# A change to a kernel

A Trainium2 kernel in Tile. Each change is traced through the code before it is run; then its result is given, and at the end why.

## The inputs

From the reference program:

~~~python
D_MODEL = 1024
BATCH = 1
SEQ = 512
DEPTH = 1
CHUNK = 64
EPS = 1e-6
A_HEADS = 8
A_DK = 128
A_DV = 256
CONV_W = 4
B_HEADS = 4
B_DK = 256
B_DV = 512
ROPE_BASE = 10000.0
D_FF = 4 * D_MODEL
A_QK = A_HEADS * A_DK
A_V = A_HEADS * A_DV
B_QK = B_HEADS * B_DK
B_V = B_HEADS * B_DV
IN_SIZES = (A_QK, A_QK, A_V, A_V, A_HEADS, A_HEADS, B_QK, B_QK, B_V, B_V, D_MODEL, D_MODEL)
D_IN = sum(IN_SIZES)
GRID_W = 64
HEAD_DIM = 64
NA_HEADS = 8
NA_KH_MAX = 8
NA_KW = 16
NA_QBLK = 16
NA_BAND = 2 * NA_KW
NA_W = NA_HEADS * HEAD_DIM
GQA_HEADS = 8
GQA_KV_HEADS = 2
GQA_QBLK = 128
ROPE_THETA = 10000.0
GQA_Q_W = GQA_HEADS * HEAD_DIM
GQA_KV_W = GQA_KV_HEADS * HEAD_DIM
MEM_TOKENS = 256
MEM_HEADS = 4
MEM_HEAD_DIM = 128
MEM_W = MEM_HEADS * MEM_HEAD_DIM
N_BRANCH = 3
BRANCH_WIDTH = 512
GATE_W = N_BRANCH * D_MODEL
IN_W = 3 * NA_W + GQA_Q_W + 2 * GQA_KV_W + MEM_W + GATE_W
N_EXPERTS = 16
EC_CAPACITY_FACTOR = 2
D_FF_EXPERT = 1024
LN_EPS = 1e-5
RMS_EPS = 1e-6
NEG_INF = -1e30
def setup_inputs(seed=0):
    out = dict(first_inputs(seed))
    for name, value in second_inputs(seed + 1).items():
        if name != "x":
            out[name + "_2"] = value
    return out
def setup_inputs(seed=0):
    import zlib
    import numpy as np
    out = dict(_drawn_inputs(seed))
    spreads = {}
    factors = {'b_gate_2': 8.0,
     'na_rpb_2': 8.0,
     'gqa_q_gain_2': 8.0,
     'gqa_k_gain_2': 8.0,
     'ln2_b_2': 2.75}
    for name, (base, spread) in spreads.items():
        noise = np.random.default_rng([zlib.crc32(name.encode()), seed]).standard_normal(out[name].shape)
        drawn = base * np.exp(spread * noise) if base else spread * noise
        out[name] = __import__('jax').numpy.asarray(drawn.astype(out[name].dtype))
    for name, factor in factors.items():
        out[name] = (out[name] * factor).astype(out[name].dtype)
    return out
~~~

## The kernel

This version passes the check below. Parts that the changes do not touch are left out, as marked.

~~~python
import math
from contextlib import ExitStack
from itertools import chain, islice as take
import numpy as np
import concourse.bass as bass
import concourse.tile as tile
from concourse import bacc, bass_utils, mybir
F32 = mybir.dt.float32
F32R = mybir.dt.float32r
I32 = mybir.dt.int32
U32 = mybir.dt.uint32
AF = mybir.ActivationFunctionType
OP = mybir.AluOpType
AX = mybir.AxisListType
PSUM = bass.MemoryType.PSUM
P = 128
D = 1024
T = 512
# ... lines 19 to 22 left out
CAP = 64
# ... lines 24 to 28 left out
def units_o(w, kb=2):
# ... lines 30 to 36 left out
def shape_constants():
# ... lines 38 to 41 left out
    c["ident"] = np.eye(P, dtype=f)
# ... lines 43 to 63 left out
    c["flip"] = np.concatenate([np.eye(64, dtype=f)[::-1]] * 2, 1)
# ... lines 65 to 137 left out
class Builder:
# ... lines 139 to 148 left out
    def unit(self, src, pool=None, bufs=None):
# ... lines 150 to 164 left out
        (nc.vector if self.units > self.SPL else nc.gpsimd).tensor_tensor(lo, raw, hi.bitcast(F32), OP.subtract)
# ... lines 166 to 168 left out
        mm(ps, a[0], b[0], start=start, stop=False)
        mm(ps, a[0], b[1], start=False, stop=False)
        mm(ps, a[1], b[0], start=False, stop=stop)
# ... lines 172 to 174 left out
    def proj_t(self, srcs, x, n=T):
        ps = self.pp.tile([P, T], F32, name="mm", tag="mm")[:, :n]
        for g, src in enumerate(srcs):
            hi, lo = self.unit(src)
            for k in range(8):
                s = slice(k * P, k * P + P)
# ... lines 181 to 186 left out
    def proj_o(self, srcs, x, k0=0, kb=2, nt=4, last=True):
        n = 1024 // kb
        ps = [self.pp.tile([P, T], F32, name="mm", tag="mm")[:, :n] for _ in range(nt)]
        for g, src in enumerate(srcs):
            hi, lo = self.unit(src)
            for tb in range(nt):
                for k in range(kb):
                    s = slice(k * n, k * n + n)
# ... lines 195 to 198 left out
    def rsqrt(self, src, n):
        nc = self.nc
        v = nc.vector
        i0 = self.sm.tile([P, n], I32, name="rsi", tag="rsi")
        y = self.sm.tile([P, n], F32, name="rsy", tag="rsy")
        a = self.sm.tile([P, n], F32, name="rsa", tag="rsa")
        v.tensor_scalar(i0, src.bitcast(I32), 1, None, op0=OP.logical_shift_right)
        v.tensor_scalar(y.bitcast(I32), i0, -1.0, float(0x5F3759DF), op0=OP.mult, op1=OP.add)
        if n == 1:
            half = self.sm.tile([P, 1], F32, name="rsh", tag="rsh")
# ... lines 209 to 217 left out
    def split(self, hi, lo, full):
        self.nc.scalar.copy(hi, full)
        self.nc.vector.tensor_tensor(lo, full, hi.bitcast(F32), OP.subtract)
    def rows_rstd(self, x, n, eps, mean):
        nc = self.nc
        ss = self.sm.tile([P, 4], F32, name="ss", tag="ss")
        for tb in range(4):
# ... lines 225 to 228 left out
    def layer1(self):
# ... lines 230 to 232 left out
        with tc.tile_pool(name="l1c", bufs=1, reuse_waits="tile") as cp:
            xn = cp.tile([P, 8, T], F32R, name="xnhi"), cp.tile([P, 8, T], F32R, name="xnlo")
            with tc.tile_pool(name="xin", bufs=1, side="right", reuse_waits="tile") as xp:
# ... lines 236 to 240 left out
                for tb in (0, 2):
                    ss = self.sm.tile([P, 2], F32, name="ssx", tag="ssx")
# ... lines 243 to 260 left out
            with tc.tile_pool(name="oan", bufs=1, reuse_waits="tile") as op:
# ... lines 262 to 267 left out
            ob = self.spooled(brb.enter_context(
                tc.tile_pool(name="brb2", bufs=1, side="right", reuse_waits="tile")), ob_d, 12, near)
# ... lines 270 to 274 left out
        self.late = ExitStack()
        def late(name):
            return self.late.enter_context(
                tc.tile_pool(name=name, bufs=1, side="right", reuse_waits="tile"))
        with tc.tile_pool(name="l1m", bufs=1, reuse_waits="tile") as cp:
            mg = cp.tile([P, 8, T], F32R, name="mghi"), cp.tile([P, 8, T], F32R, name="mglo")
            def merge_in(i, ps):
# ... lines 282 to 290 left out
                v.scalar_tensor_tensor(mg[1][:, i], ya, 0.5, mg[0][:, i].bitcast(F32),
                                       op0=OP.mult, op1=OP.subtract)
# ... lines 293 to 296 left out
            lp = late("late1")
# ... lines 298 to 303 left out
            lp = late("late2")
            self.x2t = lp.tile([P, 8, T], F32R, name="x2hi"), lp.tile([P, 8, T], F32R, name="x2lo")
            self.mlp(x1, mg)
    def branch_a(self, xn, oa_d, near, ya_d, side):
        w = self.d["w_bra"]
        with self.tc.tile_pool(name="bra", bufs=1, reuse_waits="tile") as bp:
# ... lines 310 to 345 left out
    def row(self, pool, i, eng=None):
        t = pool.tile([P, D], F32, name="row%d" % i, tag="row%d" % i)
        (eng or self.nc.scalar).dma_start(t, self.d["n_rows"][i:i + 1, :].to_broadcast([P, D]))
        return t
    def sumsq(self, acc, parts):
        nc = self.nc
        s = self.sm.tile([P, len(parts)], F32, name="sq_p", tag="sq_p")
# ... lines 353 to 359 left out
    def rstd(self, parts, n, eps):
        nc = self.nc
        s = self.sm.tile([P, 1], F32, name="rst", tag="rst")
# ... lines 363 to 365 left out
    def rows_to_cols(self, x, tb, dst):
        nc = self.nc
        ts = slice(tb * P, tb * P + P)
        for b in range(0, 8, 4):
            ps = self.pp.tile([P, T], F32, name="tp", tag="g").rearrange("p (b c) -> p b c", b=4)
            for j in range(4):
                nc.tensor.transpose(ps[:, j], x[:, (b + j) * P:(b + j) * P + P], self.ident)
            nc.scalar.copy(dst[0][:, b:b + 4, ts], ps)
            nc.vector.tensor_tensor(dst[1][:, b:b + 4, ts], ps, dst[0][:, b:b + 4, ts].bitcast(F32),
                                    OP.subtract)
    def resident(self, srcs, pool, bufs):
        return [self.unit(s, pool, bufs) for s in srcs]
    def out_tb(self, units, x, tb, n=512):
        ps = self.pp.tile([P, T], F32, name="mm", tag="mm")
        m = 2 * len(units)
        for kk in range(m):
            hi, lo = units[kk // 2]
            s = slice(kk % 2 * 512, kk % 2 * 512 + 512)
            self.mm3(ps, self.tok(x, kk, tb), (hi[:, s], lo[:, s]), kk == 0, kk == m - 1)
        return ps
    def mix1(self, mg, x1):
        nc, d = self.nc, self.d
        v = nc.vector
        with self.tc.tile_pool(name="mix", bufs=1, reuse_waits="tile") as mp:
            w = [self.resident([d["w_o"][c, g] for g in range(4)], mp, 8) for c in range(2)]
            post, pre = self.row(mp, 0), self.row(mp, 6)
            mem = mp.tile([P, 8, 256], F32R, name="memhi"), mp.tile([P, 8, 256], F32R, name="memlo")
# ... lines 393 to 395 left out
            for tb in range(4):
                ps = [self.out_tb(w[c], mg, tb) for c in range(2)]
                r = self.rstd(ps, float(D), EPS)
                for c in range(2):
                    s = slice(c * T, c * T + T)
# ... lines 401 to 404 left out
                t = mp.tile([P, D], F32, name="hrow", tag="hrow", bufs=1)
# ... lines 406 to 411 left out
    def mlp(self, x1, hn):
        tc, nc, d = self.tc, self.nc, self.d
        v, act = nc.vector, nc.scalar
        with tc.tile_pool(name="mlp", bufs=1, reuse_waits="tile") as mp:
            ah, al = self.x2t
            acc = mp.tile([P, 4, D], F32, name="acc")
            post = self.row(mp, 1)
            for f in range(4):
# ... lines 420 to 428 left out
                for c in range(2):
                    s = slice(c * T, c * T + T)
                    srcs = [d["w_dn"][c, f * 4 + g] for g in range(4)]
                    if f == 3 and c == 1:
                        w = self.resident(srcs, mp, 4)
# ... lines 434 to 451 left out
    def retention(self, xn, ncols, ob_d, near, zb_d, side, cp):
        tc, nc, d = self.tc, self.nc, self.d
        with tc.tile_pool(name="ret", bufs=1, reuse_waits="tile") as rp:
# ... lines 455 to 469 left out
    def ret_proj(self, h, xn, cur, rp, rope):
# ... lines 471 to 473 left out
        for n, base in (("q", 0), ("k", 8)):
# ... lines 475 to 479 left out
            for i, (c1, c2, op) in enumerate(((cos, sin, OP.subtract), (sin, cos, OP.add))):
# ... lines 481 to 487 left out
        ps = self.proj_o([self.d["w_vb"][h, g] for g in range(4)], xn)
        for tb in range(4):
            self.nc.scalar.copy(self.rv[h][:, tb], ps[tb])
        yield
    def ret_head(self, h, cur, ob_d, near, zb_d, rp, nbh):
        nc, pp = self.nc, self.pp
# ... lines 494 to 518 left out
        for j in range(4):
            ps = pp.tile([P, T], F32, name="rp", tag="g")
            for i in range(j + 1):
                c0 = (j - i) * P
                self.mm3(ps, [c[:, c0:c0 + P] for c in pt[i]], [c[:, i] for c in vs], i == 0, i == j)
# ... lines 524 to 529 left out
        for b in range(4):
            ps = pp.tile([P, T], F32, name="rt_p", tag="g")
            for j in range(4):
                pe.transpose(ps[:, j * P:j * P + P], o[:, j, b * P:b * P + P], self.ident)
# ... lines 534 to 547 left out
    def gdn(self, xn, ncols, oa_d, near, side):
        tc, nc, d, pp = self.tc, self.nc, self.d, self.pp
        v, act, pe = nc.vector, nc.scalar, nc.tensor
        NT = 4
        with tc.tile_pool(name="gdn", bufs=1, reuse_waits="tile") as gp:
            adt = gp.tile([P, 16], F32, name="adt")
            act.dma_start(adt, d["adt"].to_broadcast([P, 16]))
# ... lines 555 to 578 left out
            for tb in range(NT):
                pe.transpose(bd[:, tb * 16:tb * 16 + 16], bds[:, tb * P:tb * P + P], self.ident[:16, :16])
            bdv = bd[:, :64].rearrange("p (t c) -> p c t", t=NT)
            def sm(name):
                return gp.tile([P, 8, NT], F32, name=name)
            beta, g, t0, t1, t2 = sm("beta"), sm("g"), sm("t0"), sm("t1"), sm("t2")
            act.activation(beta, bdv[:, 0:8], AF.Tanh, scale=0.5)
            v.tensor_scalar(beta, beta, 0.5, 0.5, op0=OP.mult, op1=OP.add)
            v.tensor_tensor(t0, bdv[:, 8:16], adt[:, 8:16].unsqueeze(2).to_broadcast([P, 8, NT]), OP.add)
            ea = gp.tile([P, 8], F32, name="ea")
            act.activation(ea, adt[:, 0:8], AF.Exp)
            v.scalar_tensor_tensor(t1, t0, -1.0, t0, op0=OP.mult, op1=OP.max)
            act.activation(t1, t1, AF.Exp, scale=-1.0)
            v.tensor_scalar(t2, t1, 1.0, None, op0=OP.add)
            act.activation(g, t2, AF.Ln)
            v.scalar_tensor_tensor(t1, t2, 1.0, t1, op0=OP.subtract, op1=OP.subtract)
            v.reciprocal(t2, t2)
            v.tensor_tensor(t1, t1, t2, OP.mult)
            v.tensor_tensor(g, g, t1, OP.subtract)
            v.scalar_tensor_tensor(g, t0, 0.0, g, op0=OP.max, op1=OP.add)
            v.tensor_scalar(ea, ea, -1.0, None, op0=OP.mult)
            v.tensor_tensor(g, g, ea.unsqueeze(2).to_broadcast([P, 8, NT]), OP.mult)
# ... lines 601 to 610 left out
            gc, egc, egl, ld = sm("gc"), sm("egc"), sm("egl"), sm("ld")
            fl = "p h t -> p (h t)"
            v.tensor_copy(gc.rearrange(fl), gps[:, 0:32])
            act.activation(egc, gc, AF.Exp)
            v.tensor_tensor(egl.rearrange(fl), gps[:, 32:64], gc.rearrange(fl), OP.subtract)
            act.activation(egl, egl, AF.Exp)
            act.activation(ld.rearrange(fl), gps[:, 32:64], AF.Exp)
# ... lines 618 to 661 left out
    def conv_silu(self, ps, cwb, out, bufs=2):
# ... lines 663 to 665 left out
        act.activation(y, ps, AF.Copy, scale=cwb[:, 3:4])
# ... lines 667 to 674 left out
    def gdn_head(self, h, cur, oa_d, near, gp, cw, nah, dmask, lev, eye, ones, beta, gc, egc, egl, ld,
                 g_d, l_d, t_d):
        nc, pp = self.nc, self.pp
        v, act, pe = nc.vector, nc.scalar, nc.tensor
        NT = 4
        dk = 128
        ident = self.ident
        def tl(name, shape, bufs=1):
# ... lines 683 to 685 left out
        def bc(col, n):
            return col.unsqueeze(2).to_broadcast([P, NT, n])
# ... lines 688 to 690 left out
        nc.gpsimd.dma_start(gb.rearrange("p t c -> p (t c)"), g_d[h:h + 1].to_broadcast([P, T]))
        kps = ps4("kps")
        for tb in range(NT):
            pe.transpose(kps[:, tb], k[:, tb * P:tb * P + P], ident)
        ss = self.sm.tile([P, 8], F32, name="ss8", tag="ss8")
        for tb in range(NT):
# ... lines 697 to 701 left out
        for tb in range(NT):
# ... lines 703 to 715 left out
        act.activation(eg, gb, AF.Exp)
        dt = tl("dt", [P, NT, P])
        for tb in range(NT):
            v.scalar_tensor_tensor(dt[:, tb], gb[:, tb], gc[:, h, tb:tb + 1], dmask,
                                   op0=OP.subtract, op1=OP.add)
        act.activation(dt, dt, AF.Exp)
        lt = tl("lt", [P, NT, P])
        at = tl("at", [P, NT, P], 2)
        for tb in range(NT):
            if tb % 2 == 0:
                kk = pp.tile([P, T], F32, name="kk", tag="g").rearrange("p (t a c) -> p t a c", t=2, a=2)
            ts = slice(tb * P, tb * P + P)
            pe.matmul(kk[:, tb % 2], k[:, ts], kq[:, :, ts], start=True, stop=True)
            v.scalar_tensor_tensor(lt[:, tb], kk[:, tb % 2, 0], rb[:, tb:tb + 1], dt[:, tb],
# ... lines 730 to 735 left out
        act.dma_start(self.whole(ld_), lt)
# ... lines 737 to 747 left out
        for e in range(2):
            vps = ps4("vps")
            for tb in range(NT):
                pe.transpose(vps[:, tb], vv[:, e, tb * P:tb * P + P], ident)
# ... lines 752 to 754 left out
        for j in range(15):
            n = 15 - j
            m = m16[:, :n * (j + 1)].rearrange("p (a b) -> p a b", a=n)
            v.tensor_tensor(m, l16[:, j, j + 1:].unsqueeze(2).to_broadcast([32, n, j + 1]),
                            t16[:, j, :j + 1].unsqueeze(1).to_broadcast([32, n, j + 1]), OP.mult)
            v.tensor_tensor(t16[:, j + 1:, :j + 1], t16[:, j + 1:, :j + 1], m, OP.subtract)
# ... lines 761 to 767 left out
        for tb in range(NT):
            pe.transpose(tps[:, tb], tm[:, tb], ident)
        tt = tl("tt", [P, NT, P], 2)
        act.copy(tt, tps)
        for i in range(3):
            xp = ps4("xp")
            for tb in range(NT):
                pe.matmul(xp[:, tb], lt[:, tb], tm[:, tb], start=True, stop=True)
            xs = tl("xs", [P, NT, P], 1)
            v.tensor_tensor(xs, xp, lev[:, i].unsqueeze(1).to_broadcast([P, NT, P]), OP.mult)
# ... lines 778 to 784 left out
            if i < 2:
                yp = ps4("yp")
                for tb in range(NT):
                    pe.transpose(yp[:, tb], tt[:, tb], ident)
# ... lines 789 to 792 left out
        for tb in range(NT):
# ... lines 794 to 799 left out
        for tb in range(1, NT):
# ... lines 801 to 809 left out
        for tb in range(NT):
# ... lines 811 to 817 left out
            if tb < 3:
                ps2 = pp.tile([P, T], F32, name="ps2", tag="g")[:, :256]
                pe.matmul(ps2, kd[:, tb], vn, start=True, stop=True)
                S2 = tl("S", [P, 2 * P], 2)
                if tb == 0:
                    act.copy(S2, ps2)
                else:
                    v.scalar_tensor_tensor(S2, S, ld[:, h, tb:tb + 1], ps2, op0=OP.mult, op1=OP.add)
# ... lines 826 to 831 left out
        ss = self.sm.tile([P, 4], F32, name="ss", tag="ss")
        for tb in range(NT):
# ... lines 834 to 840 left out
        for tb in range(NT):
            v.tensor_scalar(on[:, tb], on[:, tb], ss[:, tb:tb + 1], None, op0=OP.mult)
        yield
        for e in range(2):
            ops = ps4("ops")
            for tb in range(NT):
                pe.transpose(ops[:, tb], on[:, tb, e * P:e * P + P], ident)
# ... lines 848 to 852 left out
    def layer2(self):
        tc, nc, d = self.tc, self.nc, self.d
        v = nc.vector
        with tc.tile_pool(name="l2", bufs=1, reuse_waits="tile") as cp:
# ... lines 857 to 864 left out
            with tc.tile_pool(name="yt", bufs=1, reuse_waits="tile") as bp:
# ... lines 866 to 868 left out
                self.late.close()
# ... lines 870 to 874 left out
                mp = self.late.enter_context(
                    tc.tile_pool(name="mg2", bufs=1, side="right", reuse_waits="tile"))
                mg = tuple(zip(*[[mp.tile([P, 8, P], F32R, name="mg%s%d" % (c, tb)) for c in "hl"]
# ... lines 878 to 881 left out
        with self.late:
            self.mix2(mg)
    def right(self, name):
        return self.keep.enter_context(self.tc.tile_pool(name=name, bufs=1, side="right", reuse_waits="tile"))
    def attention(self, yt, gates):
# ... lines 887 to 889 left out
        with tc.tile_pool(name="att", bufs=1, reuse_waits="tile") as ap:
            self.ap = ap
            cur = {}
            with tc.tile_pool(name="na", bufs=1, reuse_waits="tile") as self.np:
# ... lines 894 to 897 left out
            with tc.tile_pool(name="gqa", bufs=1, reuse_waits="tile") as self.np:
# ... lines 899 to 907 left out
        ps = self.proj_o([d["v_v"][0, g] for g in range(4)], x)
        for tb in range(4):
# ... lines 910 to 925 left out
    def softmax_tail(self, p, sums, n):
        nc = self.nc
        r = self.sm.tile([P, n], F32, name="smr%d" % n, tag="smr%d" % n)
        nc.vector.reciprocal(r, sums)
        for i in range(n):
            nc.vector.tensor_scalar(p[:, i], p[:, i], r[:, i:i + 1], None, op0=OP.mult)
    def out_rows(self, y_d, blk, ps, view=None):
# ... lines 933 to 938 left out
    def na_heads(self, j, cur, yt):
        nc, pp, ap = self.nc, self.pp, self.ap
# ... lines 941 to 944 left out
        for o in range(2):
            h = 2 * j + o
            rows = slice(o * 64, o * 64 + 64)
# ... lines 948 to 950 left out
            mx = self.sm.tile([P, 4], F32, name="nmx", tag="nmx")
            sums = self.sm.tile([P, 4], F32, name="nsum", tag="nsum")
            for cb in range(4):
# ... lines 954 to 956 left out
                pe.matmul(ps[:, cb % 2].rearrange("p (r c) -> p r c", r=8),
                          q4[rows, cb * P:cb * P + P], k4[rows, :, band:band + 32],
# ... lines 959 to 962 left out
            for cb in range(4):
                act.activation(p[:, cb], p[:, cb], AF.Exp, bias=mx[:, cb:cb + 1],
                               accum_out=sums[:, cb:cb + 1])
            yield
            self.softmax_tail(p, sums, 4)
            yield
            pt = self.np.tile([P, 2, T], F32, name="npt", tag="npt", bufs=2)
            for hf in range(2):
                tp = pp.tile([P, T], F32, name="ntp", tag="g")
                for cb in range(4):
                    pe.transpose(tp[:, cb * P:cb * P + P], p[:, cb, hf * P:hf * P + P], self.ident)
                act.copy(pt[:, hf], tp)
            yield
            for cb in range(4):
                for hf in range(2):
                    pe.matmul(pv[rows, cb * P:cb * P + P], cur["nv"][:, cb * 2 + hf, h * 64:h * 64 + 64],
# ... lines 979 to 981 left out
    def gqa_proj(self, x, cur):
# ... lines 983 to 989 left out
        nc.gpsimd.dma_start(gain.rearrange("p a b -> p (a b)"), d["gains"].to_broadcast([P, 640]))
        v.tensor_scalar(gain[:, 0:8], gain[:, 0:8], 0.125, None, op0=OP.mult)
        axial = self.load(np_, "axial", [P, 4, 64], eng=nc.gpsimd)
        ps = self.proj_o([d["v_gq"][0, g] for g in range(4)], x)
        for tb in range(4):
            act.copy(raw[:, tb, 0:8], ps[tb].rearrange("p (a b) -> p a b", a=8))
        yield
        ps = self.proj_o([d["v_gkv"][0, g] for g in range(2)], x, kb=4)
        for tb in range(4):
# ... lines 999 to 1002 left out
        for tb in range(4):
# ... lines 1004 to 1006 left out
            v.tensor_reduce(ms[:, tb * 10:tb * 10 + 10], j, AX.X, OP.add)
# ... lines 1008 to 1010 left out
        for tb in range(4):
            t = raw[:, tb]
            v.tensor_tensor(t, t, r[:, tb * 10:tb * 10 + 10].unsqueeze(2).to_broadcast([P, 10, 64]), OP.mult)
# ... lines 1014 to 1016 left out
            c = axial[:, tb, 0:32].unsqueeze(1).to_broadcast([P, 10, 32])
            s = axial[:, tb, 32:64].unsqueeze(1).to_broadcast([P, 10, 32])
# ... lines 1019 to 1023 left out
            nc.gpsimd.tensor_tensor(x1, m[0], m[1], OP.subtract)
# ... lines 1025 to 1028 left out
            v.tensor_tensor(ql, t[:, 0:8], qh.bitcast(F32), OP.subtract)
            k2 = t[:, 8:10].unsqueeze(2).to_broadcast([P, 2, 2, 64])
            k4 = parts[:, 8:12].rearrange("p (a b) c e -> p a b c e", b=2)
            act.copy(k4[:, :, 0], k2)
            v.tensor_tensor(k4[:, :, 1], k2, k4[:, :, 0].bitcast(F32), OP.subtract)
            ts = slice(tb * P, tb * P + P)
            for i in range(3):
                tp = self.pp.tile([P, T], F32, name="gqp", tag="g")
                for j in range(4):
                    pe.transpose(tp[:, j * P:j * P + P],
                                 parts[:, 4 * i + j].bitcast(F32).rearrange("p a b -> p (a b)"), self.ident)
                act.copy((qt[:, 4 * i:4 * i + 4] if i < 2 else kt)[:, :, ts], tp.rearrange("p (i c) -> p i c", i=4))
            yield
    def gqa_heads(self, j, cur, yt):
        nc, pp, ap = self.nc, self.pp, self.ap
        v, act, pe = nc.vector, nc.scalar, nc.tensor
        pts = [self.np.tile([P, 4, T], F32, name="gpt", tag="gpt", bufs=4) for _ in range(2)]
        for qb in range(4):
            qs = slice(qb * P, qb * P + P)
            for o in range(2):
# ... lines 1049 to 1051 left out
                nm = self.sm.tile([P, 1], F32, name="gnm", tag="gnm")
                sums = self.sm.tile([P, 1], F32, name="gsum", tag="gsum")
                v.tensor_reduce(nm, ps, AX.X, OP.max, negate=True)
                p = self.np.tile([P, 1, T], F32, name="gp", tag="gp", bufs=3)
                act.activation(p[:, 0], ps, AF.Exp, bias=nm, accum_out=sums)
                self.softmax_tail(p, sums, 1)
                tp = pp.tile([P, T], F32, name="gtp", tag="g")
                for kb in range(4):
                    pe.transpose(tp[:, kb * P:kb * P + P], p[:, 0, kb * P:kb * P + P], self.ident)
                act.copy(pts[o][:, :, qs], tp.rearrange("p (k c) -> p k c", k=4))
                yield
        pv = pp.tile([P, T], F32, name="gpv", tag="g")
        for kb in range(4):
# ... lines 1065 to 1075 left out
    def mem_head(self, j, cur, yt):
        nc, pp, ap = self.nc, self.pp, self.ap
        v, act, pe = nc.vector, nc.scalar, nc.tensor
        p = ap.tile([P, 4, 256], F32, name="np", tag="np", bufs=2)
        nm = self.sm.tile([P, 4], F32, name="nmx", tag="nmx")
        sums = self.sm.tile([P, 4], F32, name="nsum", tag="nsum")
        for hf in range(2):
# ... lines 1083 to 1086 left out
            v.tensor_reduce(nm[:, 2 * hf:2 * hf + 2], ps, AX.X, OP.max, negate=True)
            for i in range(2):
                qb = 2 * hf + i
                act.activation(p[:, qb], ps[:, i], AF.Exp, bias=nm[:, qb:qb + 1],
                               accum_out=sums[:, qb:qb + 1])
        yield
        self.softmax_tail(p, sums, 4)
        yield
        pv = pp.tile([P, T], F32, name="mpv", tag="g")
        for m in range(2):
            tp = pp.tile([P, T], F32, name="mtp", tag="g")
            for qb in range(4):
                pe.transpose(tp[:, qb * P:qb * P + P], p[:, qb, m * P:m * P + P], self.ident)
            pt = self.np.tile([P, T], F32, name="mpt", tag="mpt", bufs=2)
            act.copy(pt, tp)
# ... lines 1102 to 1104 left out
    def gates2(self, x, gate_d, bg):
        nc, d = self.nc, self.d
        for i in [br * 8 + b for b in range(8) for br in range(3)]:
            ps = self.proj_t([d["v_gate"][i, 0]], x)
            t = self.wk.tile([P, T], F32, name="sd", tag="sd", bufs=2)
            nc.scalar.activation(t, ps, AF.Tanh, bias=bg[:, i:i + 1], scale=0.5)
            nc.gpsimd.dma_start(gate_d[:, i], t)
            yield
    def merge2(self, yt, gate_d, mg):
        tc, nc, d = self.tc, self.nc, self.d
        v, act = nc.vector, nc.scalar
        for pr in range(4):
            un = [self.unit(d["v_br"][pr, i]) for i in range(3)]
            for o in range(2):
                b = 2 * pr + o
                s = None
                for br in range(3):
                    ps = self.pp.tile([P, T], F32, name="mm", tag="mm")
                    for k in range(4):
                        n = o * 12 + br * 4 + k
                        hi, lo = un[n // 8]
                        c = slice(n % 8 * P, n % 8 * P + P)
                        self.mm3(ps, (hi[:, c], lo[:, c]), self.blk(yt, br * 4 + k),
                                 k == 0, k == 3)
                    t = self.wk.tile([P, T], F32, name="g2", tag=("cy", "ct", "sd")[br], bufs=2)
                    nc.gpsimd.dma_start(t, gate_d[:, br * 8 + b])
                    v.scalar_tensor_tensor(t, t, 1.0, ps, op0=OP.add, op1=OP.mult)
                    if br:
                        v.tensor_tensor(t, t, s, OP.add)
                    s = t
                for tb in range(4):
                    ts = slice(tb * P, tb * P + P)
                    hi, lo = self.tok(mg, b, tb)
                    act.activation(hi, s[:, ts], AF.Copy, scale=0.5)
                    v.scalar_tensor_tensor(lo, s[:, ts], 0.5, hi.bitcast(F32), op0=OP.mult, op1=OP.subtract)
    def mean_rstd(self, st):
        v = self.nc.vector
        n = st.shape[1]
        ag = self.sm.tile([P, n, 2], F32, name="bag", tag="bag")
        for i in range(n):
            v.bn_aggr(ag[:, i], st[:, i].rearrange("p a b -> p (a b)"))
        ve = self.sm.tile([P, n], F32, name="bve", tag="bve")
        v.tensor_scalar(ve, ag[:, :, 1], LN_EPS, None, op0=OP.add)
        return ag[:, :, 0], self.rsqrt(ve, n)
    def mix2(self, mg):
        tc, nc, d = self.tc, self.nc, self.d
        v, act, pe = nc.vector, nc.scalar, nc.tensor
        self.afft = self.rt.tile([48, 256], F32, name="afft")
        v.memset(self.afft, 0.0)
        with tc.tile_pool(name="mix2", bufs=1, reuse_waits="tile") as mp:
            ps = self.proj_o([d["v_o"][0, i] for i in range(4)], mg)
            w = self.resident([d["v_o"][1, i] for i in range(4)], mp, 4)
            wr, lc = self.load(mp, "w_rt", [P, 8, 16]), self.load(mp, "lncols", [P, 2, 8])
            g, b = self.row(mp, 2), self.row(mp, 3)
            st = mp.tile([P, 4, 2, 6], F32, name="st")
            lf = mp.tile([P, 4, 16], F32, name="lf")
            for tb in range(4):
                x = self.acc[:, tb, 0:T]
                v.scalar_tensor_tensor(x, x, ALPHA, ps[tb], op0=OP.mult, op1=OP.add)
                v.bn_stats(st[:, tb, 0], x)
            lg = [self.pp.tile([P, T], F32, name="lg", tag="g") for _ in range(2)]
            lg = [lg[tb // 3][:, tb * 16:tb * 16 + 16] for tb in range(4)]
            norm = {}
            def logits(tb, h):
                tp = self.pp.tile([P, T], F32, name="tp", tag="g")
                for i in range(4):
                    c0 = h * T + i * P
                    pe.transpose(tp[:, i * P:i * P + P], self.acc[:, tb, c0:c0 + P], self.ident)
                xt = mp.tile([P, 4, P], F32, name="x3t", tag="x3t", bufs=3)
                act.copy(xt, tp.rearrange("p (a b) -> p a b", a=4))
                for i in range(4):
                    k = 4 * h + i
                    pe.matmul(lg[tb], xt[:, i], wg[:, k], start=k == 0, stop=k == 7)
            def add(tb, ps):
                x = self.acc[:, tb, T:]
                v.scalar_tensor_tensor(x, x, ALPHA, ps, op0=OP.mult, op1=OP.add)
                v.bn_stats(st[:, tb, 1], x)
                mu, r = self.mean_rstd(st[:, tb:tb + 1])
                nb = self.sm.tile([P, 1], F32, name="nb", tag="lnb")
                v.scalar_tensor_tensor(nb, mu, -1.0, r, op0=OP.mult, op1=OP.mult)
# ... lines 1185 to 1191 stand in the diff
                x, (r, nb) = self.acc[:, tb], norm[tb]
                for h in range(2):
                    hs = slice(h * T, h * T + T)
                    act.activation(x[:, hs], x[:, hs], AF.Identity, bias=nb, scale=r)
# ... lines 1196 to 1201 stand in the diff
                ps = self.out_tb(w, mg, tb)
                if tb == 0:
                    wg, cg, cb = self.router(mp, wr, lc)
                add(tb, ps)
                if tb:
                    logits(tb - 1, 1)
# ... lines 1208 to 1236 stand in the diff
        v.memset(one, 1.0)
        wg, wb = (mp.tile([P, 8, 16], F32, name="w" + c) for c in "gb")
        part = mp.tile([P, 2, 16], F32, name="part")
        for i, t in enumerate((wg, wb)):
            v.tensor_tensor(t, wr, lc[:, i].unsqueeze(2).to_broadcast([P, 8, 16]), OP.mult)
            v.tensor_reduce(part[:, i], t.rearrange("p a b -> p b a"), AX.X, OP.add)
        ps = self.pp.tile([P, T], F32, name="cc", tag="g")
        pe.matmul(ps[:, 0:32], one.to_broadcast([P, P]), part.rearrange("p a b -> p (a b)"), start=True, stop=True)
        c = mp.tile([P, 32], F32, name="cgb")
        v.tensor_copy(c, ps[:, 0:32])
        return wg, c[:, 0:16], c[:, 16:32]
    def slab(self, keep=False):
        pool, i = self.ring.pop(0)
        if not keep:
            self.ring.append((pool, i))
        return pool.tile([P, 2048], F32, name="ew%d" % i, tag="ew%d" % i)
    def expert_weights(self, e):
        nc, d = self.nc, self.d
        wg, wd = [], []
        for k in range(8):
            wg.append(self.slab())
            nc.sync.dma_start(wg[k], d["w_gu"][e, k * P:k * P + P])
        for q in range(4):
            wd.append(self.slab().rearrange("p (two n) -> p two n", two=2))
            src = d["w_ed"][e, q * 256:q * 256 + 256].rearrange("(two p) n -> p two n", two=2)
            if e == NE - 1 and q == 3:
                for i in range(2):
                    nc.sync.dma_start(wd[q][:, i], src[:, i])
            else:
                nc.sync.dma_start(wd[q], src)
        return wg, wd
    def expert_rows(self, xp, pp, gi, pair):
        nc = self.nc
        xs = xp.tile([P, D], F32, name="xs", tag="xs")
        nc.gpsimd.indirect_dma_start(
            xs, None, self.x3_d, bass.IndirectOffsetOnAxis(ap=gi[:, pair:pair + 1], axis=0))
        xst = xp.tile([P, 8, P], F32, name="xst", tag="xst")
        for h in range(2):
            tp = pp.tile([P, T], F32, name="tp", tag="tp", bufs=3)
            for i in range(4):
                c0 = (4 * h + i) * P
                nc.tensor.transpose(tp[:, i * P:i * P + P], xs[:, c0:c0 + P], self.ident)
            nc.scalar.copy(xst[:, 4 * h:4 * h + 4], tp.rearrange("p (a b) -> p a b", a=4))
        return xst
    def top_tokens(self, xp, pp, flip, other):
        nc = self.nc
        v, pe = nc.vector, nc.tensor
        vals = xp.tile([48, 2, CAP], F32, name="vals")
        idx = xp.tile([48, CAP], U32, name="idx")
        off = xp.tile([48, 1], F32, name="off")
        nc.gpsimd.memset(off, 0.0)
        nc.gpsimd.memset(off[32:48], 256.0)
        a, b = self.afft, other
        def find(r, src):
            s = slice(r * 8, r * 8 + 8)
            v.max_index(idx[:, s], vals[:, 0, s], src)
            nc.gpsimd.tensor_scalar(vals[:, 1, s], idx[:, s], off, None, op0=OP.add)
        for r in range(8):
            v.max(vals[:, 0, r * 8:r * 8 + 8], a)
            if r:
                find(r - 1, b)
            if r < 7:
                v.match_replace(b, vals[:, 0, r * 8:r * 8 + 8], a, -1.0)
                a, b = b, a
        s = slice(56, 64)
        v.max_index(idx[:, s], vals[:, 0, s], a)
        v.tensor_scalar(vals[:, 1, s], idx[:, s], off, None, op0=OP.add)
        ps = pp.tile([P, T], F32, name="rt", tag="tp", bufs=3)
        ps2 = pp.tile([P, T], F32, name="rt", tag="tp", bufs=3)
        late = xp.tile([64, 2, 16], F32, name="late")
        for i in range(2):
            pe.matmul(ps2[:64, 64 + i * 16:80 + i * 16], vals[32:48, i], self.ident[32:48, 32:48],
                      start=True, stop=True)
        v.tensor_copy(late.rearrange("p a b -> p (a b)"), ps2[:64, 64:96])
        for o in range(2):
            rows = slice(o * 64, o * 64 + 64)
            for i in range(2):
                pe.matmul(ps[rows, i * 8:i * 8 + 8], vals[:16, i], self.ident[:16, o:16:2], start=True, stop=True)
# ... lines 1315 to 1325 stand in the diff
        gate = xp.tile([P, 16], F32, name="gate")
        idf = xp.tile([P, 16], F32, name="idf")
        si = xp.tile([P, 1], I32, name="si")
        def merged(out, c, n):
            val, num = slice(c, c + n), slice(c + n, c + 2 * n)
            v.tensor_copy(rv[:, c:c + 2 * n], ps2[:, c:c + 2 * n])
            v.tensor_tensor(t[:, 0, :n], ps[:, val], rv[:, val], OP.is_ge)
            v.tensor_tensor(t[:, 1, :n], ps[:, num], rv[:, num], OP.subtract)
# ... lines 1334 to 1339 stand in the diff
            rows = slice(o * 64, o * 64 + 64)
            v.tensor_scalar(si[rows], idf[rows, 15:16], 2.0, float(o), op0=OP.mult, op1=OP.add)
        return gate, idf, gi, si
    def experts(self):
        tc, nc, d = self.tc, self.nc, self.d
        v, act, pe = nc.vector, nc.scalar, nc.tensor
        acc = self.acc
        with ExitStack() as pools:
            def pool(name, **kw):
                return pools.enter_context(tc.tile_pool(name=name, bufs=1, reuse_waits="tile", **kw))
            w2, sp, w3, xp, w5, w6 = (pool(n) for n in ("ew2", "exs", "ew3", "ex", "ew5", "ew6"))
            w4 = pool("ew4", side="right")
            pp = pools.enter_context(tc.tile_pool(name="ps4", bufs=1, space=PSUM))
            self.ew += [w6, w2, w4, w3, w5]
            self.ring = [(p, i) for p, n in zip(self.ew, self.RING) for i in range(n)]
            iota = self.load(sp, "iota", [P, T], eng=nc.sync)
            flip = self.load(sp, "flip", [64, P], eng=nc.sync)
            gate, idf, gi, si = self.top_tokens(
                sp, pp, flip, xp.tile([48, 256], F32, name="afft2", tag="at"))
            ws = [self.expert_weights(0)]
            xsts = [self.expert_rows(xp, pp, gi, 0)]
            for e in range(NE):
                oh = xp.tile([P, T], F32 if e == NE - 1 else F32R, name="oh", tag="oh")
                v.tensor_scalar(oh, iota, idf[:, e:e + 1], None, op0=OP.is_equal)
                wg, wd = ws.pop(0)
                if e < NE - 1:
                    ws.append(self.expert_weights(e + 1))
                if e == NE - 1:
                    fin, own, half, own_ps = self.final_rows(xp, pp, oh, g2, b2, spare)
                sl = slice(e % 2 * 64, e % 2 * 64 + 64)
                hg = pp.tile([P, T], F32, name="hg", tag="hg", bufs=2)
                hu = pp.tile([P, T], F32, name="hu", tag="hu", bufs=2)
                for k in range(8):
                    w = wg[k]
                    for i, dst in ((0, hg), (1, hu)):
                        for o in range(2):
                            pe.matmul(dst[o * 64:o * 64 + 64], xsts[e // 2][:, k, sl],
                                      w[:, i * 1024 + o * T:i * 1024 + o * T + T], start=k == 0, stop=k == 7)
                    if e == NE - 1:
                        own(k)
                if e % 2 and e < NE - 1:
                    xsts.append(self.expert_rows(xp, pp, gi, (e + 1) // 2))
                if e == NE - 6:
                    rows = self.final_weights()
                    spare = self.slab(True)
                    pm = spare[:, 3 * T + 256:].rearrange("p (a b) -> p a b", a=2)
                    nc.gpsimd.dma_start(pm, d["pairs"])
                if e == NE - 3:
                    g2, b2 = self.spread(pp, *rows)
                sg = xp.tile([P, T], F32, name="sg", tag="sg")
                act.activation(sg, hg, AF.Silu)
                v.tensor_tensor(sg, sg, hu, OP.mult)
                tp = pp.tile([P, T], F32, name="tp", tag="tp", bufs=3)
                for i in range(4):
                    pe.transpose(tp[:, i * P:i * P + P], sg[:, i * P:i * P + P], self.ident)
                at = xp.tile([P, 4, P], F32, name="at", tag="at")
                act.copy(at, tp.rearrange("p (a b) -> p a b", a=4))
                dn = pp.tile([P, T], F32, name="dn", tag="dn")
                for q in range(4):
                    for i in range(2):
                        grp, j = divmod(2 * q + i, 4)
                        for o in range(2):
                            pe.matmul(dn[o * 64:o * 64 + 64], at[:, j, grp * 64:grp * 64 + 64],
                                      wd[q][:, i, o * T:o * T + T], start=q == 0 and i == 0, stop=q == 3 and i == 1)
                if e == NE - 1:
                    self.last_rows(xp, pp, dn, gate[:, e:e + 1], si, pm, half, fin, own_ps)
                    break
                yh = xp.tile([P, T], F32R, name="yh", tag="at")
                yl = xp.tile([P, T], F32R, name="yl", tag="sg")
                act.activation(yh, dn, AF.Copy, scale=gate[:, e:e + 1])
                v.scalar_tensor_tensor(yl, dn, gate[:, e:e + 1], yh.bitcast(F32), op0=OP.mult, op1=OP.subtract)
                for tb in range(4):
                    for o in range(2):
                        hf = slice(o * 64, o * 64 + 64)
                        ps = pp.tile([P, T], F32, name="sc", tag="tp", bufs=3)
                        pe.matmul(ps, oh[hf, tb * P:tb * P + P], yh[hf], start=True, stop=False)
                        pe.matmul(ps, oh[hf, tb * P:tb * P + P], yl[hf], start=False, stop=True)
                        dst = acc[:, tb, o * T:o * T + T]
                        v.scalar_tensor_tensor(dst, dst, 1.0 if e else ALPHA, ps, op0=OP.mult, op1=OP.add)
    def final_weights(self):
        gb = self.slab(True)
        rows = gb[:4, 3 * T:]
        self.nc.gpsimd.dma_start(rows, self.d["n_rows"][4:6].rearrange("a (b c) -> (a b) c", b=2))
        return gb, rows
    def spread(self, pp, gb, rows):
        nc = self.nc
        for i in range(4):
            ps = pp.tile([P, T], F32, name="tp", tag="tp", bufs=3)
            nc.tensor.matmul(ps, self.ident[:4, i:i + 1].to_broadcast([4, P]), rows, start=True, stop=True)
            nc.scalar.copy(gb[:, i * T:i * T + T], ps)
        return gb[:, :D], gb[:, D:]
    def final_rows(self, xp, pp, oh, g, b, sp):
# ... lines 1432 to 1434 left out
        def bank():
            return pp.tile([P, T], F32, name="tp", tag="tp", bufs=3)
        ps = bank()
        for tb in range(4):
            pe.transpose(ps[:, tb * 64:tb * 64 + 64], oh[:64, tb * P:tb * P + P], self.ident[:64, :64])
# ... lines 1440 to 1451 left out
        for tb in range(4):
# ... lines 1453 to 1458 left out
        for tb in range(4):
# ... lines 1460 to 1466 left out
    def last_rows(self, xp, pp, dn, gate, si, pm, half, fin, own):
        nc = self.nc
        v, act, pe = nc.vector, nc.scalar, nc.tensor
        for tb in range(4):
# ... lines 1471 to 1480 left out
        ps = pp.tile([P, T], F32, name="tp", tag="tp", bufs=3)
# ... lines 1482 to 1489 left out
        nc.gpsimd.tensor_tensor(zg, zg, t, OP.subtract)
# ... lines 1491 to 1495 left out
    def build(self):
# ... lines 1497 to 1503 left out
        with tc.tile_pool(name="const", bufs=1) as cp, \
                tc.tile_pool(name="small", bufs=4) as self.sm, \
                tc.tile_pool(name="dram", bufs=1, space=bass.MemoryType.DRAM) as self.dp, \
                ExitStack() as self.keep:
            self.rt = cp
            self.ident = self.load(cp, "ident", [P, P])
            self.dense()
            self.experts()
    def dense(self):
        tc = self.tc
        with tc.tile_pool(name="psd", bufs=4, space=PSUM) as self.pp, \
                tc.tile_pool(name="wts", bufs=1, reuse_waits="tile") as self.wp, \
# ... lines 1516 to 1518 left out
            with self.late:
# ... lines 1520 to 1536 left out
~~~

## The check

Each version is built for the chip and then run in the instruction-level simulator with its race detector on. The run must end, and the outputs must be finite and agree with the reference within bounds. A version can fail by a data race, a semaphore race, a deadlock, NaN or inf, wrong values, a read of memory that it has not written, or a refusal by the build. The simulator fills memory that was never written with NaN and refuses most reads of bytes that still belong to an earlier tile. Tile gives a tile its slot at its first write; tiles of one tag take their slots in the order in which the code first writes them, while other ready work may be reordered; a deadlock over slots is found when the kernel is built.

## Change 1, to the kernel above

~~~diff
--- before.py
+++ after.py
@@ -1185,7 +1185,7 @@
                 norm[tb] = r, nb
             def fix(tb):
                 r, nb = norm[tb]
-                t = self.sm.tile([P, 16], F32, name="lt", tag="lt")
+                t = mp.tile([P, 16], F32, name="lt", tag="lt", bufs=2)
                 v.scalar_tensor_tensor(t, cg, nb, cb, op0=OP.mult, op1=OP.add)
                 v.scalar_tensor_tensor(lf[:, tb], lg[tb], r, t, op0=OP.mult, op1=OP.add)
             def rows(tb):
@@ -1196,6 +1196,21 @@
                     (v if tb < 2 else nc.gpsimd).tensor_tensor(x[:, hs], x[:, hs], g[:, hs], OP.mult)
                     nc.gpsimd.tensor_tensor(x[:, hs], x[:, hs], b[:, hs], OP.add)
                 nc.gpsimd.dma_start(self.x3_d[tb * P:tb * P + P], x)
+            aft = self.pp.tile([P, T], F32, name="aft", tag="g")
+            def softmax(i):
+                x = lf[:, 2 * i:2 * i + 2]
+                nm = mp.tile([P, 2], F32, name="rnm", tag="rnm", bufs=2)
+                sums = mp.tile([P, 2], F32, name="rsum", tag="rsum", bufs=2)
+                v.tensor_reduce(nm, x, AX.X, OP.max)
+                v.tensor_tensor(x, x, nm.unsqueeze(2).to_broadcast([P, 2, 16]), OP.subtract)
+                act.activation(x, x, AF.Exp)
+                v.tensor_reduce(sums, x, AX.X, OP.add)
+                v.reciprocal(sums, sums)
+                v.tensor_tensor(x, x, sums.unsqueeze(2).to_broadcast([P, 2, 16]), OP.mult)
+                part = slice(i * 32, i * 32 + 16)
+                for j in range(2):
+                    pe.matmul(aft[part, j * P:j * P + P], x[:, j], self.ident, start=True, stop=True)
+                v.tensor_copy(self.afft[part], aft[part, :256])
             for tb in range(4):
                 if tb == 3:
                     logits(tb, 0)
@@ -1208,29 +1223,15 @@
                     fix(tb - 1)
                 if tb in (1, 2):
                     rows(tb - 1)
+                if tb == 2:
+                    softmax(0)
                 if tb < 3:
                     logits(tb, 0)
             logits(3, 1)
             fix(3)
-            nm = mp.tile([P, 4], F32, name="rnm")
-            sums = mp.tile([P, 4], F32, name="rsum")
-            af = mp.tile([P, 4, 16], F32, name="af")
-            v.tensor_reduce(nm, lf, AX.X, OP.max)
-            v.tensor_tensor(af, lf, nm.unsqueeze(2).to_broadcast([P, 4, 16]), OP.subtract)
-            act.activation(af, af, AF.Exp)
+            softmax(1)
             rows(2)
             rows(3)
-            v.tensor_reduce(sums, af, AX.X, OP.add)
-            v.reciprocal(sums, sums)
-            v.tensor_tensor(af, af, sums.unsqueeze(2).to_broadcast([P, 4, 16]), OP.mult)
-            tp = self.pp.tile([P, T], F32, name="tp", tag="g")
-            for tb in range(4):
-                rows = slice(tb // 2 * 32, tb // 2 * 32 + 16)
-                c0 = tb % 2 * P
-                pe.matmul(tp[rows, c0:c0 + P], af[:, tb], self.ident, start=True, stop=True)
-            for i in range(2):
-                rows = slice(i * 32, i * 32 + 16)
-                v.tensor_copy(self.afft[rows], tp[rows, :256])
     def router(self, mp, wr, lc):
         v, pe = self.nc.vector, self.nc.tensor
         one = mp.tile([P, 1], F32, name="one")
@@ -1315,11 +1316,6 @@
         for o in range(2):
             rows = slice(o * 64, o * 64 + 64)
             pe.matmul(ps2[rows, 0:16], flip[:, rows], late[:, :, o::2], start=True, stop=True)
-        for o in range(2):
-            rows = slice(o * 64, o * 64 + 64)
-            for i in range(2):
-                pe.matmul(ps[rows, 16 + i * 16:32 + i * 16], vals[:16, i], self.ident[:16, :16], start=True, stop=True)
-        pe.matmul(ps2[:, 16:48], flip, late.rearrange("p a b -> p (a b)"), start=True, stop=True)
         rv = xp.tile([P, 48], F32, name="rv")
         t = xp.tile([P, 2, 16], F32, name="pick")
         gi = xp.tile([P, 8], I32, name="gi")
@@ -1334,6 +1330,11 @@
             v.tensor_tensor(t[:, 0, :n], t[:, 0, :n], t[:, 1, :n], OP.mult)
             v.tensor_tensor(out, t[:, 0, :n], rv[:, num], OP.add)
         merged(gi, 0, 8)
+        for o in range(2):
+            rows = slice(o * 64, o * 64 + 64)
+            for i in range(2):
+                pe.matmul(ps[rows, 16 + i * 16:32 + i * 16], vals[:16, i], self.ident[:16, :16], start=True, stop=True)
+        pe.matmul(ps2[:, 16:48], flip, late.rearrange("p a b -> p (a b)"), start=True, stop=True)
         merged(idf, 16, 16)
         v.tensor_tensor(gate, ps[:, 16:32], rv[:, 16:32], OP.max)
         for o in range(2):
~~~

### Trace

1. The diff, hunk by hunk.
 - `fix`: the scratch `t` [P,16] moves from `self.sm` (bufs=4) to `mp`, tag "lt", bufs=2.
 - New `aft`: a PSUM tile, tag "g" of `self.pp`. New `softmax(i)`: works in place on `lf[:, 2i:2i+2]`, with `rnm` and `rsum` [P,2] (bufs=2), two matmuls into `aft`, and a copy to `self.afft`.
 - Loop: `softmax(0)` at tb == 2. After the loop `softmax(1)` comes before `rows(2)` and `rows(3)`; the old block with `af`, `rnm`, `rsum` and the `tp` tile goes.
 - `top_tokens`: five matmuls into `ps[:,16:48]` and `ps2[:,16:48]` move from before `merged(gi, 0, 8)` to after it.

2. `t` in `fix`. It is written whole by `v.scalar_tensor_tensor(t, cg, nb, cb, ...)` and read by the next line only. fix(0) and fix(1) take two slots, and fix(2) reuses fix(0)'s slot after its reader. cg and cb come from `router` at tb=0, while fix(0) runs at tb=1. Per partition `mp` loses 16+16+256 = 288 bytes and gains 2×64 + 2×8 + 2×8 = 160, and `sm` loses a tag. No growth arises.

3. Are the two `lf` rows of `softmax(0)` written before they are read? tb=1 runs `logits(0,1)`, `fix(0)`; tb=2 runs `logits(1,1)`, `fix(1)`, `rows(1)`, then `softmax(0)`. So `lf[:,0]` and `lf[:,1]` are complete. For `softmax(1)`: fix(2) is in tb=3, and fix(3) stands immediately before the call. Both pairs are written in full, 16 columns each.

4. Does the in-place update spoil a later read? `softmax(0)` touches `lf[:,0:2]`; fix(2) and fix(3) write `lf[:,2]` and `lf[:,3]`. The old reader of `lf` as a whole is removed, and `router` does not take it. Inside `softmax` the chain is reduce max, subtract, Exp, reduce add, reciprocal, multiply. Each step alternates between VectorE and ScalarE or follows on VectorE; the Trainium skill says that DRAIN does not make a same-engine read-after-write safe, so a wait is needed, and the tile framework emits it from the access history. Shapes: x [P,2,16], nm [P,2] broadcast to [P,2,16]. This is the former arithmetic on two token blocks at a time.

5. The matmuls. `x[:, j]` is [128,16] as the stationary operand and `self.ident` [128,128] is the moving operand, so the output is [16,128]. For i=0, `part` is 0:16, columns 0:128 and 128:256; for i=1, `part` is 32:48. Token block tb = 2i+j lands at rows i*32 and columns j*128, exactly the removed `tb // 2 * 32` and `tb % 2 * P`. Starts 0 and 32 are quadrant starts. Does the j=1 matmul with start=True destroy j=0's product? By the Trainium skill's PSUM page, the first-matmul flag clears only bits over the bank and quadrants, not data, and nothing accumulates onto j=0 afterwards. The product survives.

6. The copy `v.tensor_copy(self.afft[part], aft[part, :256])` reads only those 16 rows × 256 columns, all written. Rows 16:32 of `afft` keep the memset zero, as before. The j=1 write on PE and the copy on VectorE lie in one bank; same-tile dependencies serialise them. Between the i=0 copy and the i=1 matmuls the quadrant differs, and the same tracker orders the bank. No collision remains.

7. Does a long-lived `aft` starve tag "g"? The pool is `psd` with bufs=4, so four slots. First writes in code order: cc (tb 0, released after its copy), tp(0,0), lg[0], tp(0,1), tp(1,0), tp(1,1), aft, tp(2,0), tp(3,0), lg[1], tp(2,1), tp(3,1). After `softmax(0)`, lg[0] and aft are live. At tb=3, tp(3,0) takes a third slot and lg[1] the fourth; tp(2,0) must give its slot up first, which its `act.copy` into `xt` does without needing any later "g" tile.

8. Question: can tp(2,1) wait on something behind it? With lg[0], aft and lg[1] held, one slot remains, that of tp(3,0), freed by the copy to its `xt`. `xt` has three slots: users (2,0), (3,0), (2,1). The matmuls that release them write lg[0] and lg[1], which already have slots. tp(2,1) therefore gets its bank, lg[0] finishes at fix(2), and tp(3,1) follows. The first write of aft needs fix(1), hence logits(1,1), all earlier in the tag's order. No cycle closes.

9. Accumulation groups next to the new code. In lg[0], the tb=1 group ends with logits(1,1) before logits(2,0) starts the next with start=True; lg[2] stays open while logits(3,0) begins in the other bank. `aft` is a bank of its own, so its start flags cannot clear the open bits of lg[0] or lg[1].

10. `rows(2)` and `rows(3)` now follow `softmax(1)`. They use `self.acc` and `norm[tb]`, neither written by `softmax`. `norm[tb]` holds `sm` tiles with bufs=4; four calls fit, and moving `lt` out does not alter those tags. The removed loop variable `rows` shadowed the function only after its last call. The new name `part` in `softmax` is local.

11. `top_tokens`. `merged(gi, 0, 8)` reads `ps[:,0:8]`, `ps[:,8:16]` and `ps2[:,0:16]`. Writers: `ps[rows, i*8:i*8+8]` for both row halves, and `ps2[rows, 0:16]`, all still ahead. It copies to `rv[:,0:16]` only. The moved matmuls then write columns 16:48 of both banks, 64 rows per half for `ps` and 128 for `ps2`. Their start flags clear bits, leaving columns 0:16 intact, and nothing accumulates later.

12. `merged(idf, 16, 16)` reads `ps[:,16:32]`, `ps[:,32:48]`, `ps2[:,16:48]`, after the moved writes. `gate` reads `ps[:,16:32]` and `rv[:,16:32]`, also after. `late`, `vals` and `flip` are not altered between the old and new place. VectorE reading columns 0:16 while PE writes 16:48 of one bank would collide, but the accesses are to one tile and the bank tracker orders them. Tag "tp" gains no tile, so its three slots count as before.

13. Weighing: no step leaves a fault. The riskiest new access is the write to `aft`, whose bank stays held across tb=3 beside lg[0] and lg[1]; the four slots of tag "g", with `act.copy(xt, ...)` freeing the fourth each time, close it. The in-place `lf` is closed by the disjoint pairs. The forecast is that the version runs to the end with matching values.

Verdict before the run: it passes the check (chance of passing: 90 in 100).

### Result

The version passed the check.

## Why change 1 passed

A near version was refused by the build:

~~~text
ValueError: Not enough space for pool "ew4" with 32 kb per partition, max_allocated=0 in MemoryType.SB. There was 31.875 kb per partition left
  Pool allocated at kernel.py:1350
  line 1535, in kernel: nc = build(arrays)
  line 1531, in build: b.build()
  line 1505, in build: with tc.tile_pool(name="const", bufs=1) as cp, \
~~~

From that version to this one:

~~~diff
--- before.py
+++ after.py
@@ -1186,5 +1186,5 @@
             def fix(tb):
                 r, nb = norm[tb]
-                t = self.sm.tile([P, 16], F32, name="lt", tag="lt")
+                t = mp.tile([P, 16], F32, name="lt", tag="lt", bufs=2)
                 v.scalar_tensor_tensor(t, cg, nb, cb, op0=OP.mult, op1=OP.add)
                 v.scalar_tensor_tensor(lf[:, tb], lg[tb], r, t, op0=OP.mult, op1=OP.add)
@@ -1200,6 +1200,6 @@
             def softmax(i):
                 x = lf[:, 2 * i:2 * i + 2]
-                nm = self.sm.tile([P, 2], F32, name="rnm", tag="rnm")
-                sums = self.sm.tile([P, 2], F32, name="rsum", tag="rsum")
+                nm = mp.tile([P, 2], F32, name="rnm", tag="rnm", bufs=2)
+                sums = mp.tile([P, 2], F32, name="rsum", tag="rsum", bufs=2)
                 v.tensor_reduce(nm, x, AX.X, OP.max)
                 v.tensor_tensor(x, x, nm.unsqueeze(2).to_broadcast([P, 2, 16]), OP.subtract)
~~~

The tight place is the `small` pool. `build` opens it as `tc.tile_pool(name="small", bufs=4)` and keeps it open through `self.experts()`, so each tag in it takes four slots while `pool("ew4", side="right")` asks for 32 KiB per partition. The `mix2` pool is a `with` block that ends before `experts`, so its tags cost nothing there.

The near version placed `rnm` and `rsum` in `self.sm` and left `lt` there. The message shows 31.875 KiB left, 128 bytes short. Unpadded, the two [P,2] tags take 2×4×8 = 64 bytes, less than the shortfall, so slots are likely padded to 32 bytes: 2×4×32 = 256 bytes. On that count the earlier kernel had 32.125 KiB for the pool.

The passing version writes `mp.tile([P, 2], ..., bufs=2)` for both and moves `lt` too, which frees 4×64 = 256 bytes. About 32.375 KiB then remains (derived, not printed). The rule comes from the message; the pool lifetimes come from the code.

The other new risk, `aft` holding a bank of tag "g" beside `lg[0]` and `lg[1]`, is met by four slots: `act.copy(xt, ...)` frees the remaining one each time.

On a chip. No chip run of this version is shown, and a pass in the simulator leaves that open.

The trace in hindsight. The forecast was right. Step 2 decided the space question: `mp` loses 288 bytes and gains 160 unpadded (320 and 256 if slots pad to 32 bytes), and "`sm` loses a tag". It did not see that what `sm` holds matters: `small` stays open under `ew4`, where the near version fell 128 bytes short. Step 13 named `aft` as the riskiest access instead. Steps 7 and 8 recount correctly: twelve tiles of tag "g" in the stated order, four slots. The result settles the doubts on slots, in-place `lf` and the moved matmuls for the simulator. Step 10 rests partly on the left-out end of `rsqrt`.

To carry over. When a change adds small tiles, check how long their pool stays open and multiply each new tag by its `bufs` (the tile's own where it is given, else the pool's) and slot padding: a few bytes in a pool that outlives the phase can refuse a large pool opened later.
